# A change to a kernel

A Trainium2 kernel in Tile. Each change is traced through the code before it is run; then its result is given, and at the end why.

## The inputs

From the reference program:

~~~python
D_MODEL = 1024
BATCH = 1
SEQ = 512
DEPTH = 1
HEAD_DIM = 128
DN_HEADS = D_MODEL // 256
DN_WIDTH = DN_HEADS * HEAD_DIM
CONV_WIDTH = 4
CHUNK = 64
SWA_GROUPS = ((128, 1), (512, 4), (2048, 16))
N_GROUPS = 3
SWA_HEADS = D_MODEL // 256
SWA_WIDTH = SWA_HEADS * HEAD_DIM
ROPE_DIM = HEAD_DIM // 4
ROPE_THETA = 500000.0
N_BRANCHES = 2
EPS = 1e-6
NEG_INF = -1e30
IN_SIZES = (3 * DN_WIDTH, DN_WIDTH, DN_HEADS, DN_HEADS,
            N_GROUPS * SWA_WIDTH, N_GROUPS * SWA_WIDTH, N_GROUPS * SWA_WIDTH, SWA_WIDTH,
            N_BRANCHES * D_MODEL)
IN_COLS = sum(IN_SIZES)
DEPTH_2 = 2
N_MEM = 256
GRID_W = 64
Q_BLOCK = 128
NEG_INF_2 = -1e30
D_FF = 2816
MLA_HEADS = 8
MLA_Q_LORA = 256
MLA_KV_LORA = 128
MLA_NOPE = 64
MLA_ROPE = 32
MLA_QK = MLA_NOPE + MLA_ROPE
MLA_V = 64
ROPE_THETA_2 = 10000.0
SWA_HEADS_2 = 4
SWA_KV_HEADS = 2
SWA_GROUP = SWA_HEADS_2 // SWA_KV_HEADS
SWA_DH = 64
SWA_WINDOW = 128
NA_HEADS = 4
NA_DH = 64
NA_KR = 8
NA_KC = 16
MEM_HEADS = 4
def setup_inputs(seed=0):
    out = dict(first_inputs(seed))
    for name, value in second_inputs(seed + 1).items():
        if name != "x":
            out[name + "_2"] = value
    return out
def setup_inputs(seed=0):
    import zlib
    import numpy as np
    out = dict(_drawn_inputs(seed))
    spreads = {}
    factors = {'norm_w': 3.901,
     'dn_dt_bias': 8.0,
     'dn_norm_w': 5.719,
     'q_norm_w': 8.0,
     'k_norm_w': 8.0,
     'ffn1_norm_2': 4.515,
     'mla_q_norm_2': 6.844,
     'mla_kv_norm_2': 3.129,
     'mla_q_gain_2': 6.515,
     'mla_k_gain_2': 6.236,
     'swa_q_gain_2': 8.0,
     'swa_k_gain_2': 8.0,
     'swa_sink_2': 6.525,
     'na_q_gain_2': 8.0,
     'na_k_gain_2': 8.0,
     'mem_norm_x_2': 8.0,
     'mem_norm_m_2': 8.0,
     'mem_q_gain_2': 8.0,
     'mem_k_gain_2': 8.0,
     'ffn2_norm_2': 7.004}
    for name, (base, spread) in spreads.items():
        noise = np.random.default_rng([zlib.crc32(name.encode()), seed]).standard_normal(out[name].shape)
        drawn = base * np.exp(spread * noise) if base else spread * noise
        out[name] = __import__('jax').numpy.asarray(drawn.astype(out[name].dtype))
    for name, factor in factors.items():
        out[name] = (out[name] * factor).astype(out[name].dtype)
    return out
~~~

## The kernel

This version passes the check below. Parts that the changes do not touch are left out, as marked.

~~~python
from contextlib import ExitStack
import numpy as np
import concourse.bass as bass
import concourse.tile as tile
from concourse import mybir
F32 = mybir.dt.float32
F32R = mybir.dt.float32r
BF16 = mybir.dt.bfloat16
AF = mybir.ActivationFunctionType
OP = mybir.AluOpType
AX = mybir.AxisListType
T = 512
D = 1024
KD = D // 128
# ... lines 15 to 17 left out
HFF = NFF // 2
EPS = 1e-6
NEG = -1e30
CH = 2176
# ... lines 22 to 26 left out
def _chunks(w, width):
    return np.stack([_ktile(w[:, i:i + width]) for i in range(0, w.shape[1], width)])
class Packer:
    def __init__(self):
        self.parts, self.at, self.n = [], {}, 0
    def add(self, name, a):
        a = np.asarray(a, np.float32).reshape(128, -1)
        self.at[name] = (self.n, a.shape[1])
# ... lines 35 to 37 left out
        return np.ascontiguousarray(np.concatenate(self.parts, axis=1))
# ... lines 39 to 51 left out
    parts = []
# ... lines 53 to 65 left out
    same = (a[:, None] // 64) == (a[None, :] // 64)
    parts = [np.where(same & (a[:, None] <= a[None, :]), 0.0, NEG)]
# ... lines 68 to 95 left out
def prep(I):
    I = {k: np.asarray(v) for k, v in I.items()}
    A = {}
# ... lines 99 to 105 left out
    for l in range(L2):
# ... lines 107 to 110 left out
        for n, d in (("mla", 64), ("swa", 64), ("na", 64), ("mem", 64)):
            for s in "qk":
# ... lines 113 to 117 left out
                else:
                    c = np.concatenate([g, g])
                p.add(f"{n}{s}g{l}", c[:, None])
        p.add(f"sink{l}", _rows(I["swa_sink_2"][l]))
    A["cst"] = p.array()
    P0 = p
    t = I["conv_w"][0][:, 0, :]
    p = Packer()
    p.add("conv", t.T.reshape(12, 128, 4).transpose(1, 0, 2))
    p.add("alog", _rows(np.tile(I["dn_a_log"][0], 4)))
    p.add("dt", _rows(np.tile(I["dn_dt_bias"][0], 4)))
    p.add("dng", _rows(I["dn_norm_w"][0]))
    p.add("qg", _rows(I["q_norm_w"][0].reshape(-1)))
    p.add("kg", _rows(I["k_norm_w"][0].reshape(-1)))
    a = np.arange(128)
    same = (a[:, None] // 64) == (a[None, :] // 64)
# ... lines 134 to 138 left out
    cc = np.concatenate([c, c], 1).reshape(128, 4, 32)
    ss = np.concatenate([-s, s], 1).reshape(128, 4, 32)
    p.add("cos", cc)
    p.add("sin", ss)
# ... lines 143 to 147 left out
    p.add("cos", np.concatenate([c, c], 1).reshape(4, 128, 32).transpose(1, 0, 2))
    p.add("sin", np.concatenate([-s, s], 1).reshape(4, 128, 32).transpose(1, 0, 2))
    A["c2"] = p.array()
    P2 = p
    w = I["w_in"][0]
    ba = np.zeros((D, 128), np.float32)
    ba[:, :8] = w[:, 2048:2056]
    A["w_ba"] = _ktile(ba)
    A["w_qkv"] = _chunks(w[:, :1536], 256)
    A["w_dnz"] = _chunks(w[:, 1536:2048], 256)
    o = 2056
    sw = w[:, o:o + 4608].reshape(D, 3, 3, 4, 128).transpose(0, 3, 1, 2, 4).reshape(D, 4608)
    A["w_swa"] = _chunks(sw, 256)
    o += 4608
    A["w_swz"] = _chunks(w[:, o:o + 512], 256)
    o += 512
    A["w_gate"] = _chunks(w[:, o:o + 2048], 256)
    A["w_bdn"] = _chunks(I["w_branch_dn"][0], 512)
    A["w_bsw"] = _chunks(I["w_branch_swa"][0], 512)
    A["w_out"] = _chunks(I["w_out"][0], 256)
    for l in range(L2):
        for n in ("ffn1", "ffn2"):
            w = I[f"{n}_w_in_2"][l]
            w = np.concatenate([w[:, :FF].reshape(D, NFF, 128), w[:, FF:].reshape(D, NFF, 128)], axis=2).reshape(D, -1)
            A[f"{n}_a{l}"] = _chunks(w, 256)
            w = I[f"{n}_w_out_2"][l]
            A[f"{n}_b{l}"] = np.concatenate([_chunks(w[:FF // 2], 128), _chunks(w[FF // 2:], 128)])
        w = I["w_mix_in_2"][l]
        A[f"mixq{l}"] = _ktile(w[:, :256])
        A[f"mixkv{l}"] = _ktile(w[:, 256:384])
        sq = w[:, 416:672].reshape(D, 4, 64)[:, [0, 2, 1, 3]].reshape(D, 256)
        za = np.concatenate([w[:, 384:416], sq, w[:, 672:928]], axis=1)
        A[f"mixA{l}"] = _chunks(za, 272)
        A[f"mixN{l}"] = _chunks(w[:, 928:], 256)
        w = I["mla_w_uq_2"][l]
        A[f"uq{l}"] = np.stack([_ktile(w[:, :384]), _ktile(w[:, 384:])])
        A[f"ukv{l}"] = I["mla_w_ukv_2"][l].reshape(128, 2, 4, 2, 64).transpose(1, 0, 3, 2, 4).reshape(2, 128, 512)
        w = I["w_mix_out_2"][l]
# ... lines 186 to 193 stand in the diff
    return A, (P0.at, P1.at, P2.at)
class Prog:
    def __init__(self, ctx, tc, A, at, O):
        self.tc, self.nc, self.A, self.at, self.O = tc, tc.nc, A, at, O
        P = lambda n, b, **k: ctx.enter_context(tc.tile_pool(name=n, bufs=b, **k))
        self.p_c = P("c", 1)
        self.p_w = P("w", 4)
        self.p_x = P("x", 4)
        self.p_h = P("h", 9)
        self.p_r = P("r", 1)
        self.p_b = P("b", 9)
        self.p_s = P("s", 4)
        self.ctx = ctx
        self.scope = None
        PS = bass.MemoryType.PSUM
        self.q_acc = P("acc", 3, space=PS)
        self.q_s = P("ss", 2, space=PS)
        self.q_t = P("st", 3, space=PS)
        self.due, self.clock, self.bg = [], 0, []
        self.room(768, raw=3, k=1, p=3, pt=2)
    def room(self, width, **pools):
        if self.scope:
            self.scope.close()
        self.scope = self.ctx.enter_context(ExitStack())
        self.width = width
        for name, bufs in pools.items():
            setattr(self, f"p_{name}", self.scope.enter_context(self.tc.tile_pool(name=f"{name}{width}", bufs=bufs)))
    def start(self):
        self.cst = self.const("cst", self.at[0])
        self.ident = self.c("ident")
        self.ones = self.c("ones")
        self.half = self.p_c.tile([128, 1], F32, name="half")
        self.nc.vector.memset(self.half, -0.5)
    def later(self, n, fn, *a):
        self.due.append((self.clock + n, len(self.due), fn, a))
    def tick(self, steps=1):
        self.clock += 1
        while True:
            run = [d for d in self.due if d[0] <= self.clock]
            if not run:
                break
            d = min(run, key=lambda d: d[0])
            self.due.remove(d)
            d[2](*d[3])
        for _ in range(steps):
            self.step()
    def step(self):
        while self.bg:
            try:
                next(self.bg[0])
                return True
            except StopIteration:
                self.bg.pop(0)
        return False
    def flush(self):
        while self.due:
            self.tick(0)
        while self.step():
            pass
    def const(self, name, at, pool=None):
        n = self.A[name].shape[1]
        t = (pool or self.p_c).tile([128, n], F32, name=name, tag=name)
        self.nc.sync.dma_start(t, self.A[name])
        return t, at
    def c(self, name, src=None):
        t, at = src or self.cst
        o, n = at[name]
        return t[:, o:o + n]
    def b(self, dt=F32):
        return self.p_b.tile([128, 512], dt, name="b", tag="b")
    def p(self):
        return self.p_p.tile([128, self.width], F32, name="p", tag="p")
    def pt(self, dt=F32):
        return self.p_pt.tile([128, self.width], dt, name="pt", tag="pt")
    def x4(self, dt=F32R):
        return self.p_x.tile([128, 4, 512], dt, name="x", tag="x")
    def h(self, dt=F32):
        return self.p_h.tile([128, 4, 512], dt, name="h", tag="h")
    def acc(self):
        return self.q_acc.tile([128, 512], F32, name="acc", tag="acc")
    def ss(self):
        return self.q_s.tile([128, 512], F32, name="ss", tag="ss")
    def st(self):
        return self.q_t.tile([128, 512], F32, name="st", tag="st")
# ... lines 278 to 284 stand in the diff
        per = k if k * c <= CH // 2 else -(-k // 2)
# ... lines 286 to 293 stand in the diff
                s = slice(i * m // parts, (i + 1) * m // parts)
                nc.scalar.activation(h[:, s], r[:, s], AF.Copy)
                low.tensor_tensor(l[:, s], r[:, s], h[:, s].bitcast(F32), op=OP.subtract)
            hi += [h[:, o:o + c] for o in range(0, m, c)]
            lo += [l[:, o:o + c] for o in range(0, m, c)]
        return hi, lo
    def split(self, src, hi, lo, scale=None):
        nc = self.nc
        if scale is None:
            nc.scalar.activation(hi, src, AF.Copy)
            nc.vector.tensor_tensor(lo, src, hi.bitcast(F32), op=OP.subtract)
        else:
            nc.scalar.activation(hi, src, AF.Copy, scale=scale)
            nc.vector.scalar_tensor_tensor(lo, src, scale, hi.bitcast(F32), op0=OP.mult, op1=OP.subtract)
    def gemm_f(self, ps, wh, wl, c0, c1, x, first=True, last=True):
        mm = self.nc.tensor.matmul
        n = len(x)
        for k, (xh, xl) in enumerate(x):
            a, b = wh[k][:, c0:c1], wl[k][:, c0:c1]
            mm(ps, a, xh, start=first and k == 0, stop=False)
            mm(ps, a, xl, start=False, stop=False)
            mm(ps, b, xh, start=False, stop=last and k == n - 1)
    def gemm_f2(self, pa, pb, wh, wl, c0, x, late=1):
        mm = self.nc.tensor.matmul
        n = len(x)
        for ks in (range(n - late), range(n - late, n)):
            for ps, c in ((pa, c0), (pb, c0 + 128)):
                for k in ks:
                    a, b = wh[k][:, c:c + 128], wl[k][:, c:c + 128]
                    mm(ps, a, x[k][0], start=k == 0, stop=False, skip_group_check=True)
                    mm(ps, a, x[k][1], start=False, stop=False, skip_group_check=True)
                    mm(ps, b, x[k][0], start=False, stop=k == n - 1, skip_group_check=True)
    def gemm_t(self, ps, x, sel, wh, wl, c0, c1, ks=None):
        mm = self.nc.tensor.matmul
        n = len(x)
        part = dict(skip_group_check=True) if ks else {}
        for k in ks or range(n):
            a, b = sel(x[k][0]), sel(x[k][1])
            mm(ps, a, wh[k][:, c0:c1], start=k == 0, stop=False, **part)
            mm(ps, a, wl[k][:, c0:c1], start=False, stop=False, **part)
            mm(ps, b, wh[k][:, c0:c1], start=False, stop=k == n - 1, **part)
    def turn(self, ps, src, n=4):
        for i in range(n):
            self.nc.tensor.transpose(ps[:, i * 128:(i + 1) * 128], src(i), self.ident)
    def rsqrt(self, out, ms, scale, eps=EPS):
        n = ms.shape[1]
        self.nc.vector.tensor_scalar(out, ms, scale, eps, op0=OP.mult, op1=OP.add)
        self.nc.gpsimd.tensor_tensor(out, out, self.half.to_broadcast([128, n]), op=OP.pow)
    def norm_split(self, xt, gain, out=None, n=T, parts_first=False):
        return Norm(self, xt, gain, out, n, parts_first)
    def col_sums(self, acc, sels):
        ps = self.st()
        for i, s in enumerate(sels):
            self.nc.tensor.matmul(ps[:, i:i + 1], s(acc), self.ones[:, 0:1], start=True, stop=True)
        return ps[:, :len(sels)]
    def row_ps(self, cols):
        ps = self.ss()
        for i in range(4):
            self.nc.tensor.matmul(ps[:, i * 128:(i + 1) * 128], cols[:, i:i + 1].to_broadcast([128, 128]),
                                  self.ident, start=True, stop=True)
        return ps
    def row(self, cols, R=None):
        ps = self.row_ps(cols)
        if R is None:
            R = self.p_r.tile([128, 512], F32, name="R", tag="R")
        self.nc.scalar.activation(R, ps, AF.Copy)
        return R
    def piped(self, items, lag=2):
        n = len(items)
        for i in range(n + lag + 1):
            for stage, j in ((1, i - lag), (0, i), (2, i - lag - 1)):
                if 0 <= j < n:
                    items[j][stage]()
            yield
    def pipe(self, items, lag=2, steps=1):
        for _ in self.piped(items, lag):
            self.tick(steps)
class Norm:
    def __init__(self, g, xt, gain, out=None, n=T, parts_first=False):
        self.g, self.acc, self.parts, self.n = g, None, [], n
        for k in range(KD):
            if out is None and k % 4 == 0:
                hi, lo = g.x4(), g.x4()
            xh, xl = out[k] if out else (hi[:, k % 4], lo[:, k % 4])
# ... lines 378 to 385 left out
    def add(self, acc, x, scale, engine=None):
        g, nc = self.g, self.g.nc
        sq = g.b()[:, :self.n]
# ... lines 389 to 394 left out
        (engine or nc.gpsimd).tensor_tensor(acc, acc, sq, op=OP.add)
        return acc
    def cols(self, extra=()):
        if self._rc is None:
            g = self.g
            sels = [nat(i) for i in range(self.n // 128)] + list(extra)
            self._rc = g.p_s.tile([128, 8], F32, name="rc", tag="rc", bufs=3)[:, :len(sels)]
            g.rsqrt(self._rc, g.col_sums(self.acc, sels), 1.0 / D)
        return self._rc
# ... lines 404 to 407 left out
def nat(i):
    return lambda t: t[:, i * 128:(i + 1) * 128]
# ... lines 410 to 413 left out
def bc(col, n):
    return col[:, :, None].to_broadcast([128, col.shape[1], n])
def tview(xt):
    return lambda k: xt[k // 4][:, k % 4]
def hs(h):
    return slice(h * 128, (h + 1) * 128)
def v3(t):
    return t.rearrange("p (h i) -> p h i", h=4)
def first_block(g):
    nc, A = g.nc, g.A
    xt = [g.h(), g.h()]
    X = tview(xt)
# ... lines 426 to 430 left out
    norm = g.norm_split(X, g.c("norm_w"), parts_first=True)
# ... lines 432 to 434 left out
    C = lambda n: g.c(n, c1)
# ... lines 436 to 450 left out
    def rates():
        rc = norm.cols([mod4(i) for i in range(4)])
        R = norm.row()
# ... lines 454 to 457 left out
        ps = g.st()
# ... lines 459 to 469 left out
        nc.scalar.activation(cv(T2), cv(T2), AF.Ln, bias=1.0)
# ... lines 471 to 473 left out
        ps = g.st()
# ... lines 475 to 479 left out
    qkv, sums = {}, {}
    def conv_tile(ps, which, h):
# ... lines 482 to 491 left out
        if which < 2:
            sq = g.b()
# ... lines 494 to 508 left out
    S = {}
# ... lines 510 to 544 left out
        ps = g.ss()
# ... lines 546 to 552 left out
        ps = g.ss()
# ... lines 554 to 578 left out
    for n, which in enumerate((0, 1, 2)):
        qkv[which] = g.h()
        for half in range(2):
            wh, wl = nw if n == 0 and half == 0 else g.chunk3(A["w_qkv"][which * 2 + half], 8, 1, nc.gpsimd)
# ... lines 583 to 591 left out
    rc, R = norm.cols(), norm.row()
# ... lines 593 to 600 left out
        ps = g.st()
        g.turn(ps, lambda h: N[:, hs(h)])
        nc.vector.tensor_tensor(v3(Ts[p]), v3(ps), CB("M1"), op=OP.mult)
        nc.vector.tensor_tensor(v3(Ts[p]), v3(Ts[p]), idb, op=OP.add)
        nc.gpsimd.tensor_tensor(v3(Us[p]), v3(N), CB("M1T"), op=OP.mult)
        nc.gpsimd.tensor_tensor(v3(Us[p]), v3(Us[p]), idb, op=OP.add)
# ... lines 607 to 615 left out
        ps = packed(g.ss(), b)
# ... lines 617 to 619 left out
    def inv_tu(p, b):
        X = Xs.pop(p)
# ... lines 622 to 648 left out
    for _ in inverse():
# ... lines 650 to 654 left out
        ps = g.ss()
# ... lines 656 to 661 left out
    def scan():
        St = None
        for p in range(4):
# ... lines 665 to 670 left out
            for c in range(2):
# ... lines 672 to 674 left out
                first, last = p == 0 and c == 0, p == 3 and c == 1
# ... lines 676 to 687 left out
                if not last:
                    pss = g.ss()
# ... lines 690 to 697 left out
                    nc.tensor.matmul(pso[r, hs(h)], S["at"][r, p, hc(h)], vn[r, hs(h)], start=first and h == 0, stop=True, skip_group_check=True)
                yield
            sq = g.b()
# ... lines 701 to 713 left out
        ps = g.st()
# ... lines 715 to 717 left out
    for half in range(2):
        wh, wl = g.chunk3(A["w_dnz"][half], 8)
        for p in range(4):
# ... lines 721 to 724 left out
            zv = z.rearrange("p (h d) -> p h d", h=2)
# ... lines 726 to 731 left out
    for half in range(2):
        wh, wl = g.chunk3(A["w_swz"][half], 8)
# ... lines 734 to 748 left out
    R = g.row(rc[:, 4:8])
    swT = g.h()
    def attn_first(hd, q4, k4, v4):
# ... lines 752 to 754 left out
        for r in range(4):
# ... lines 756 to 759 left out
            P = g.p()
# ... lines 761 to 780 left out
    gain = {0: C("qg").rearrange("p (g d) -> p g d", g=3), 1: C("kg").rearrange("p (g d) -> p g d", g=3)}
# ... lines 782 to 807 left out
    def place(ys, blocks, qk):
        for j in qk:
            hd, i = blocks[j]
            ps = g.st()
            g.turn(ps, lambda r: ys[r // 2].rearrange("p (r b d) -> p r b d", r=2, b=2)[:, r % 2, j])
            nc.scalar.activation(heads[hd][i // 3][:, i % 3], ps, AF.Copy)
    for ci in range(18):
        wh, wl = g.chunk3(A["w_swa"][ci], 8)
# ... lines 816 to 819 left out
        qk = [j for j in range(2) if blocks[j][1] < 6]
# ... lines 821 to 838 left out
    parts = {}
    def branch(i, src):
        hi, lo = g.h(F32R), g.h(F32R)
        for k in range(4):
            g.split(src[:, k], hi[:, k], lo[:, k])
        parts[i] = [(hi[:, k], lo[:, k]) for k in range(4)]
    sig = []
    for m in range(8):
        wh, wl = g.chunk3(A["w_gate"][m], 8)
# ... lines 848 to 863 left out
    for half in range(2):
        wd = g.chunk3(A["w_bdn"][half], 4)
        ws = g.chunk3(A["w_bsw"][half], 4)
        for j in range(4):
# ... lines 868 to 875 left out
            if j == 0:
                hi, lo = g.x4(), g.x4()
            mh, ml = hi[:, j], lo[:, j]
            g.split(a, mh, ml)
            merged.append((mh, ml))
    xt = [g.h(), g.h()]
    X = tview(xt)
    for k in range(KD):
        nc.sync.dma_start(X(k), A["x"][k])
    for m in range(4):
        wh, wl = g.chunk3(A["w_out"][m], 8)
        pa, pb = g.acc(), g.acc()
        g.gemm_f2(pa, pb, wh, wl, 0, merged, 2 if m == 0 else 1)
        for j, ps in enumerate((pa, pb)):
            xk = X(2 * m + j).rearrange("p (l r) -> p l r", r=4)
            nc.vector.tensor_tensor(xk, xk, ps.rearrange("p (r l) -> p l r", r=4), op=OP.add)
    return xt
def ffn(g, name, l, xt, x, row, done=None):
    nc, A = g.nc, g.A
    X = tview(xt)
    wa, wb = A[f"{name}_a{l}"], A[f"{name}_b{l}"]
    for half in range(2):
        hh, hl = [g.h(F32R) for _ in range(3)], [g.h(F32R) for _ in range(3)]
        hv = [(hh[f // 4][:, f % 4], hl[f // 4][:, f % 4]) for f in range(HFF)]
        for f in range(HFF):
            wh, wl = g.chunk3(wa[half * HFF + f], 8)
            pg, pu = g.acc(), g.ss()
            g.gemm_f2(pg, pu, wh, wl, 0, x) if half == 0 and f == 0 else (
                g.gemm_f(pg, wh, wl, 0, 128, x), g.gemm_f(pu, wh, wl, 128, 256, x))
            R = row()
# ... lines 906 to 910 left out
            g.split(t, *hv[f])
            g.tick()
        for d in range(KD):
            wh, wl = g.chunk3(wb[half * KD + d], HFF)
            cuts = (0, 256, T) if done and half and d == KD - 1 else (0, T)
            for c in map(slice, cuts, cuts[1:]):
                ps = g.ss()[:, c]
                g.gemm_f(ps, wh, wl, 0, 128, [(a[:, c], b[:, c]) for a, b in hv])
                nc.vector.scalar_tensor_tensor(X(d)[:, c], ps, 0.5, X(d)[:, c], op0=OP.mult, op1=OP.add)
                if done and half:
                    done(d, c)
            g.tick()
class Attn:
    def __init__(self, g, nh, d, qT, kT, v, o, window=None, bias=None, sink=None, done=None, by_head=False, per=1, order=None):
        self.g, self.nh, self.d, self.qT, self.kT, self.v, self.o = g, nh, d, qT, kT, v, o
        self.window, self.bias, self.sink, self.done, self.by_head = window, bias, sink, done, by_head
        self.st, self.per, self.step = {}, per, nh // per
        self.order = order
    def items(self):
        if self.order:
            st = lambda f, *a: (lambda: f(*a))
            o = self.order
            return [(st(self.scores2, i, o[j], o[j + 1]) if j % 2 == 0 else (lambda: None), st(self.turn, i, h), st(self.values, i, h))
                    for i in range(4) for j, h in enumerate(o)]
        order = [(h, i) for h in range(self.nh) for i in range(4)] if self.by_head else [(i, h) for i in range(4) for h in range(self.nh // self.per)]
        return [tuple((lambda f, a=a, b=b: (lambda: f(a, b)))(f) for f in (self.scores, self.turn, self.values)) for a, b in order]
    def tile_head(self, a, b):
        return (b, a) if self.by_head else (a, b)
    def scores(self, a, b):
        g, nc = self.g, self.g.nc
        i, h = self.tile_head(a, b)
        n_in = 4 if self.by_head else self.nh
        lo, hi = self.window(i)
        n = hi - lo
        if b == 0:
            self.st[a] = g.small(32)
# ... lines 947 to 962 stand in the diff
            nc.vector.tensor_tensor_reduce(P[:, :w], s, self.bt(h, lo, hi), -1.0,
                                           self.sink[:, h:h + 1] if self.sink is not None else 3e38, OP.add, OP.min, mx)
            nc.scalar.activation(P[:, :w], P[:, :w], AF.Exp, scale=-1.0, bias=mx, accum_out=l)
        else:
            nc.vector.tensor_reduce(mx, s.rearrange("p (j k) -> p j k", j=per) if per > 1 else s, axis=AX.X, op=OP.max, negate=True)
            for j in range(per):
                c = slice(j * w, (j + 1) * w)
                nc.scalar.activation(P[:, c], s[:, c], AF.Exp, bias=mx[:, j:j + 1], accum_out=l[:, j:j + 1])
        self.st[a, b] = P
    def scores2(self, i, h0, h1):
        g, nc = self.g, self.g.nc
        lo, hi = self.window(i)
        w = (hi - lo) * 128
        if h0 == self.order[0]:
            self.st[i] = g.small(32)
            self.bt = self.bias(i)
        m, n_in = self.st[i], self.nh
        ss = [g.ss()[:, :w] for h in (h0, h1)]
        qk = [(self.qT(h, i), [t[:, lo * 128:hi * 128] for t in self.kT(h)]) for h in (h0, h1)]
        for a, b in ((0, 0), (0, 1), (1, 0)):
            for s, (q, k) in zip(ss, qk):
                nc.tensor.matmul(s, q[a], k[b], start=a + b == 0, stop=a == 1)
        for s, h in zip(ss, (h0, h1)):
            P = g.p()
            mx, l = m[:, h:h + 1], m[:, n_in + h:n_in + h + 1]
            nc.vector.tensor_tensor_reduce(P[:, :w], s, self.bt(h, lo, hi), -1.0,
                                           self.sink[:, h:h + 1] if self.sink is not None else 3e38, OP.add, OP.min, mx)
            nc.scalar.activation(P[:, :w], P[:, :w], AF.Exp, scale=-1.0, bias=mx, accum_out=l)
            self.st[i, h] = P
    def turn(self, a, b):
        g, nc = self.g, self.g.nc
        i, h = self.tile_head(a, b)
        lo, hi = self.window(i)
        n = (hi - lo) * self.per
        P = self.st.pop((a, b))
        t = g.st()
        g.turn(t, lambda k: P[:, hs(k)], n)
        PT = g.pt()
        if self.per > 1:
            nc.vector.tensor_copy(PT[:, :n * 128], t[:, :n * 128])
        else:
            nc.scalar.activation(PT[:, :n * 128], t[:, :n * 128], AF.Copy)
        self.st[a, b] = PT
    def values(self, a, b):
# ... lines 1007 to 1009 left out
        lo, hi = self.window(i)
        PT = self.st.pop((a, b))
# ... lines 1012 to 1014 left out
        for j in range(self.per):
            c, hj = (b + j * self.step) * d, h + j * self.step
            for k in range(n):
                nc.tensor.matmul(self.pso[:, c:c + d], PT[:, hs(j * n + k)], self.v(lo + k, hj), start=k == 0, stop=k == n - 1)
        if b < n_in // self.per - 1:
            return
        m = self.st.pop(a)
        l = m[:, n_in:2 * n_in]
        r = m[:, 2 * n_in:3 * n_in]
        if self.sink is not None:
            nc.vector.tensor_tensor(r, m[:, :n_in], self.sink, op=OP.subtract)
            nc.scalar.activation(r, r, AF.Exp)
# ... lines 1027 to 1030 left out
        nc.vector.tensor_tensor(o if self.by_head else hv(o), hv(self.pso[:, :n_in * d]), bc(r, d), op=OP.mult)
        if self.done:
            self.done(a)
class Latent:
    def __init__(self, g, q, k, v):
        self.g, self.q, self.k, self.v, self.st = g, q, k, v, {}
        self.acc, self.o = None, None
    def items(self):
        return [tuple((lambda f=f, h=h, n=n: f(h, n)) for f in (self.scores, self.turn, self.values)) for h in range(8) for n in range(4)]
    def scores(self, h, i):
        g, nc = self.g, self.g.nc
        if (h % 2, i) == (0, 0):
            self.st["m", h // 2] = g.small(16)
        m, n = self.st["m", h // 2], 2 * i + h % 2
        mx, l = m[:, n:n + 1], m[:, 8 + n:9 + n]
        s = g.ss()
        nc.tensor.matmul(v3(s), self.q[h // 4][:96, i, hs(h % 4)], self.k[h // 4][:96, :, hs(h % 4)], start=True, stop=True)
        P = g.p()
        nc.vector.tensor_reduce(mx, s, axis=AX.X, op=OP.max, negate=True)
        self.last = nc.scalar.activation(P, s, AF.Exp, bias=mx, accum_out=l)
        self.st[h, i] = P
# ... lines 1052 to 1058 left out
        hi, lo = g.pt(F32R), g.pt(F32R)
        g.split(t, hi, lo)
        self.st["t", h, n] = hi, lo
    def values(self, h, n):
# ... lines 1063 to 1066 left out
        ps = self.ps[:, i * 256:i * 256 + 256]
        P = self.st.pop(("t", h, n))
# ... lines 1069 to 1080 left out
        if h % 2:
# ... lines 1082 to 1088 left out
            sq = g.b()
# ... lines 1090 to 1094 left out
    def out(self, gain):
        g, nc = self.g, self.g.nc
        rc = g.small(4)
        g.rsqrt(rc, g.col_sums(self.acc, [nat(i) for i in range(4)]), 1.0 / 512)
        ps = g.row_ps(rc)
        hi, lo, parts = g.h(F32R), g.h(F32R), []
        for k in range(4):
            o = self.o[:, k]
            nc.vector.tensor_tensor(o, o, ps, op=OP.mult)
            parts.append((hi[:, k], lo[:, k]))
            g.split(o, *parts[-1], gain[:, k:k + 1])
        return parts
def near(i):
    return max(i - 1, 0), min(i + 2, 4)
def head_norm(g, z, nh, d):
    nc = g.nc
    sq = g.b()[:, :nh * d]
    zv, sv = z.rearrange("p (h d) -> p h d", h=nh), sq.rearrange("p (h d) -> p h d", h=nh)
    m = g.small(2 * nh)
    nc.scalar.activation(sq, z, AF.Square)
    nc.vector.reduce_sum(m[:, :nh], sv, axis=AX.X)
    g.rsqrt(m[:, nh:2 * nh], m[:, :nh], 1.0 / d)
    nc.vector.tensor_tensor(zv, zv, bc(m[:, nh:2 * nh], d), op=OP.mult)
# ... lines 1118 to 1121 left out
def rope_tables(g, c2, l, s, tab):
    gain = g.c(f"mla{s}r{l}")
# ... lines 1124 to 1138 left out
class MemKV:
    def __init__(self, g, l):
        nc, A = g.nc, g.A
        self.g, self.l = g, l
        hl = g.x4(), g.h(F32R)
        part = lambda t, k: t[:, k // 2, (k % 2) * 256:(k % 2) * 256 + 256]
        def X(k):
            if k % 2 == 0:
                self.raw = g.b()
                nc.sync.dma_start(self.raw, A["mem"][:, k * 256:(k + 2) * 256])
            return self.raw[:, (k % 2) * 256:(k % 2) * 256 + 256]
        views = {}
        self.norm = g.norm_split(lambda k: views.setdefault(k, X(k)) if k not in views else views[k], g.c(f"mem_norm_m{l}"),
                                 out=[(part(hl[0], k), part(hl[1], k)) for k in range(KD)], n=256)
        self.k, self.v = g.b(), g.b()
    def project(self, kv):
        g, nc, z = self.g, self.g.nc, self.v if kv else self.k
        wh, wl = g.chunk3(g.A[f"memkv{self.l}"][kv], 8)
# ... lines 1157 to 1166 left out
        ps = g.st()
        g.turn(ps, lambda n: self.k[:, (n % 2) * 256 + (n // 2) * 128:(n % 2) * 256 + (n // 2) * 128 + 128])
        self.kT = g.b(F32R), g.b(F32R)
        g.split(ps, *self.kT)
def mixer(g, l, xt, c2):
    nc, A = g.nc, g.A
    X = tview(xt)
    norm = g.norm_split(X, g.c(f"mix_norm{l}"))
# ... lines 1175 to 1179 left out
    def latent(k, ps, gain):
        sq = g.b()
# ... lines 1182 to 1184 left out
    wh, wl = g.chunk3(A[f"mixq{l}"], 8)
    pa, pb = g.acc(), g.acc()
    g.gemm_f2(pa, pb, wh, wl, 0, x)
    gain = g.c(f"mlaq{l}")
# ... lines 1189 to 1191 left out
    wh, wl = g.chunk3(A[f"mixkv{l}"], 8)
    ps = g.acc()
    g.gemm_f(ps, wh, wl, 0, 128, x)
    latent(2, ps, g.c(f"mlakv{l}"))
    rc = g.p_s.tile([128, 8], F32, name="rc", tag="rc", bufs=3)
    ps = g.st()
# ... lines 1198 to 1202 left out
        ps = g.st()
# ... lines 1204 to 1216 left out
    zs = g.h()
    nw = g.chunk3(A[f"mixA{l}"][0], 8)
    for c in range(2):
        wh, wl = nw
# ... lines 1221 to 1234 left out
    def turned(z, c, hi, lo, gain=None):
        ps = g.st()
# ... lines 1237 to 1243 left out
    gain = g.c(f"grp_out_gain{l}")
    parts, turns = {}, []
    def group(name, o, i, k0):
        m, sq = g.small(2), g.b()
# ... lines 1248 to 1254 left out
    def group_turn(name, o, i, k0):
# ... lines 1256 to 1258 left out
        ps = g.st()
        g.turn(ps, lambda c: o[:, i, hs(c)], 2)
        for k in range(2):
            y, hl = ps[:, hs(k)], parts[name][k]
            if name == "na":
                y = y.rearrange("p (c r) -> p c r", r=8)
                hl = [t.rearrange("p (r c) -> p c r", r=8)[:, 16 * i:16 * i + 16] for t in hl]
            else:
                hl = [t[:, hs(i)] for t in hl]
            g.split(y, *hl, gain[:, k0 + k:k0 + k + 1])
    half = lambda t, hb: t[hb * 64:hb * 64 + 64]
# ... lines 1270 to 1284 left out
        ps = g.st()
# ... lines 1286 to 1305 left out
        ps = g.st()
# ... lines 1307 to 1314 left out
    ks = g.small(4)
    uw = {}
    def queries(hh, i):
        if i == 0:
            mq[hh] = g.x4(F32) if hh else g.h()
            uw["q"] = g.chunk3(A[f"uq{l}"][hh], 2)
        wq, q = uw["q"], mq[hh]
        y = g.b()[:, :384]
        ps = g.acc()
        g.gemm_t(ps[:, :384], cq, nat(i), *wq, 0, 384)
        nc.scalar.activation(y, ps[:, :384], AF.Copy, scale=fc[:, i:i + 1])
        head_norm(g, y, 4, 96)
        rope(g, h4(y)[:, :, 64:], tq, i, 4)
        g.later(3, heads_out, y, q, i, True)
    def keys(hh, i):
# ... lines 1330 to 1338 left out
        ps = g.acc()
# ... lines 1340 to 1342 left out
        kv = h4(y)
        ps = g.acc()
        g.gemm_t(ps[:, :256], ckv, nat(i), *wkv, 0, 256)
        nc.scalar.activation(kv[:, :, :64], h4(ps[:, :256]), AF.Copy, scale=fc[:, 4 + i:5 + i])
        sq, m = g.b()[:, :256], g.small(8)
# ... lines 1348 to 1351 left out
        nc.vector.tensor_tensor(kv[:, :, :64], kv[:, :, :64], bc(m[:, 4:8], 64), op=OP.mult)
        nc.vector.tensor_tensor(kv[:, :, 64:], kk[:, i:i + 1].to_broadcast([128, 4, 32]), bc(m[:, 4:8], 32), op=OP.mult)
        g.later(3, heads_out, y, k, i, False)
    def mla_prep(items):
        for f, hh, i in items:
            f(hh, i)
            yield
    g.bg.append(mla_prep([(queries, 0, i) for i in range(4)]))
    for c in range(3):
        wh, wl = nw
        for j in range(2):
            if c < 2 and j == 1:
                nw = g.chunk3(A[f"mixN{l}"][c + 1], 8)
            ps = g.acc()
            g.gemm_f(ps, wh, wl, j * 128, j * 128 + 128, x)
            y = g.b()
            nc.scalar.activation(y.rearrange("p (c r) -> p c r", r=8), by_col(ps), AF.Copy)
            g.later(2, na_tile, c, j, y)
            if c == 1 and j == 0:
                g.bg.append(g.piped(swa.items()))
            g.tick(5)
    def out_proj(name):
        w, x = A[f"mixo_{name}{l}"], parts[name]
        n = 8 // len(x)
        for m in range(KD // n):
            wh, wl = g.chunk3(w[m], len(x))
            for j in range(n):
                ps, d = g.ss(), n * m + j
                g.gemm_f(ps, wh, wl, j * 128, j * 128 + 128, x)
                nc.vector.tensor_tensor(X(d), X(d), ps, op=OP.add)
                yield
    def na_bias(j):
        lo, hi = near(j)
# ... lines 1385 to 1388 left out
    g.bg.append(mla_prep([(f, hh, i) for f, hh in ((keys, 0), (queries, 1), (keys, 1)) for i in range(4)]))
    g.bg.append(out_proj("swa"))
    nq, nk = g.h(F32R), g.x4()
    gn = gain_col(g, "na", l, 0.125)
    g.tick()
    for c in range(2):
        f = turned if c == 0 else lambda *a: g.later(1, turned, *a)
        f(zn, c, nq[:, c], nq[:, 2 + c], gn)
        f(zn, 2 + c, nk[:, c], nk[:, 2 + c])
    na = Attn(g, 4, 64, lambda h, i: tuple(half(nq[:, c + h // 2, hs(i)], h % 2) for c in (0, 2)),
              lambda h: [half(nk[:, c + h // 2], h % 2) for c in (0, 2)],
              lambda t, h: znv[:, t, h * 64:(h + 1) * 64], lambda j: zn[:, j, :256],
              near, na_bias, None, lambda i: g.later(1, group, "na", zn, i, 6), order=(0, 1, 2, 3))
    g.pipe(na.items())
    while g.step():
        pass
    def rest():
        yield
        split_values(1)
        for n, t in enumerate(turns):
            g.later(1 + n, group_turn, *t)
        for _ in range(20):
            yield
        yield from out_proj("na")
    split_values(0)
    g.bg.append(rest())
    mla = Latent(g, mq, mkk, mv)
    for n, _ in enumerate(g.piped(mla.items(), 3)):
        g.tick()
        if n == 20:
            with g.tc.issue_after(mla.last.ins):
                mem = MemKV(g, l)
    parts["mla"] = mla.out(gain)
# ... lines 1422 to 1483 stand in the diff
def last_norm(g, xt, gain):
    nc = g.nc
    X = tview(xt)
    sums = []
    def done(d, c):
        sq = g.b()
        nc.scalar.activation(sq[:, c], X(d)[:, c], AF.Square)
        if d < KD - 1:
            nc.scalar.activation(X(d), X(d), AF.Copy, scale=gain[:, d:d + 1])
            if sums:
                nc.gpsimd.tensor_tensor(sums[0], sums[0], sq, op=OP.add)
            else:
                sums.append(sq)
            return
        nc.vector.tensor_scalar(X(d)[:, c], X(d)[:, c], gain[:, d:d + 1], None, op0=OP.mult)
        tiles = range(c.start // 128, c.stop // 128)
        ps, rc = g.st(), g.small(2)
        for n, i in enumerate(tiles):
            for t in (sums[0], sq):
                nc.tensor.matmul(ps[:, n:n + 1], t[:, hs(i)], g.ones[:, 0:1], start=t is sums[0], stop=t is sq)
        g.rsqrt(rc, ps[:, :2], 1.0 / D)
        ps, R = g.ss()[:, c], g.b()[:, c]
        for n in range(2):
            nc.tensor.matmul(ps[:, hs(n)], rc[:, n:n + 1].to_broadcast([128, 128]), g.ident, start=True, stop=True)
        nc.scalar.activation(R, ps, AF.Copy)
        for j in range(2):
            for k in range(3):
                nc.vector.tensor_tensor(X(4 * j + k)[:, c], X(4 * j + k)[:, c], ps, op=OP.mult)
            nc.gpsimd.tensor_tensor(X(4 * j + 3)[:, c], X(4 * j + 3)[:, c], R, op=OP.mult)
            nc.sync.dma_start(g.O["out"][4 * j:4 * j + 4, :, c].rearrange("k p t -> p k t"), xt[j][:, :, c])
    return done
def second_block(g, xt):
    nc = g.nc
    X = tview(xt)
    g.room(512, raw=2, k=1, p=5, pt=4)
    c2 = g.const("c2", g.at[2], g.p_k)
    norm = g.norm_split(X, g.c("ffn1_norm0"))
# ... lines 1521 to 1528 stand in the diff
        if l + 1 < L2:
            gg = g.p_s.tile([128, 8], F32, name="gg", tag="gg", bufs=1)
            nc.vector.tensor_tensor(gg, gb, g.c(f"ffn1_norm{l + 1}"), op=OP.mult)
            norm = g.norm_split(X, gg)
            acc2 = None
            for k in range(KD):
                acc2 = norm.add(acc2, X(k), gb[:, k:k + 1])
            x, state = norm.parts, {}
            def row(norm=norm, acc2=acc2, gb=gb, state=state):
                if not state:
                    rc = norm.cols()
                    t = g.small(8)
                    nc.vector.tensor_tensor(t[:, :4], rc, rc, op=OP.mult)
                    nc.vector.tensor_tensor(t[:, :4], t[:, :4], g.col_sums(acc2, [nat(i) for i in range(4)]), op=OP.mult)
                    g.rsqrt(t[:, 4:8], t[:, :4], 1.0 / D)
                    nc.vector.tensor_tensor(t[:, 4:8], t[:, 4:8], rc, op=OP.mult)
                    state["R"] = g.row(t[:, 4:8])
                    ps = g.row_ps(rc)
                    for k in range(KD):
                        nc.vector.scalar_tensor_tensor(X(k), X(k), gb[:, k:k + 1], ps, op0=OP.mult, op1=OP.mult)
                return state["R"]
def body(tc, A, at, O):
    with ExitStack() as ctx:
        g = Prog(ctx, tc, A, at, O)
        second_block(g, first_block(g))
def kernel(**inputs):
    import concourse.bacc as bacc
    from concourse.bass_utils import run_bass_kernel_spmd
    arrays, at = prep(inputs)
    arrays = {f"in_{k}": v for k, v in arrays.items()}
    nc = bacc.Bacc("TRN2", target_bir_lowering=False, num_devices=1)
    A = {k[3:]: nc.dram_tensor(k, v.shape, mybir.dt.from_np(v.dtype), kind="ExternalInput").ap() for k, v in arrays.items()}
    O = {"out": nc.dram_tensor("out_0", (KD, 128, T), F32, kind="ExternalOutput").ap()}
    with tile.TileContext(nc, schedule_with_timeline_sim=True) as tc:
        body(tc, A, at, O)
    r = run_bass_kernel_spmd(nc, [arrays], core_ids=[0])
    y = np.asarray(r.results[0]["out_0"]).reshape(D, T)
    return np.ascontiguousarray(y.T)[None]
~~~

## The check

Each version is built for the chip and then run in the instruction-level simulator with its race detector on. The run must end, and the outputs must be finite and agree with the reference within bounds. A version can fail by a data race, a semaphore race, a deadlock, NaN or inf, wrong values, a read of memory that it has not written, or a refusal by the build. The simulator fills memory that was never written with NaN and refuses most reads of bytes that still belong to an earlier tile. Tile gives a tile its slot at its first write; tiles of one tag take their slots in the order in which the code first writes them, while other ready work may be reordered; a deadlock over slots is found when the kernel is built. The race detector takes semaphore waits and drains, with what follows from them, as order. Queue order serves between TensorE's matmuls and transposes, except in the row-tile case below; on another engine it does not order a compute instruction's write after an earlier compute instruction's read, whatever the distance. It also counts as data races, when nothing orders them, two engines on one PSUM bank and 32-partition quadrant, reads included; two matmuls from different row tiles of one tiling mode into one bank and quadrant; and two Pool instructions in which different Q7 cores both read or both write the same 16 partitions, the cores being counted from each operand's start partition. A wait on an engine's compute instruction covers its earlier compute instructions. Most reads of SBUF or PSUM bytes last written under another tensor's name are refused, padding included.

## Change 1, to the kernel above

~~~diff
--- before.py
+++ after.py
@@ -186,8 +186,10 @@
         A[f"mixo_mla{l}"] = _chunks(w[:512], 256)
         A[f"mixo_swa{l}"] = _chunks(w[512:768], 512)
         A[f"mixo_na{l}"] = _chunks(w[768:], 512)
-        A[f"memq{l}"] = _chunks(I["mem_w_q_2"][l], 256)
-        A[f"memkv{l}"] = _chunks(I["mem_w_kv_2"][l], 256)
+        order = lambda w: w.reshape(D, 4, 64)[:, [0, 2, 1, 3]].reshape(D, 256)
+        A[f"memq{l}"] = _chunks(order(I["mem_w_q_2"][l]), 256)
+        w = I["mem_w_kv_2"][l]
+        A[f"memkv{l}"] = _chunks(np.concatenate([order(w[:, :256]), w[:, 256:]], axis=1), 256)
         A[f"memo{l}"] = _ktile(I["mem_w_o_2"][l])
         A[f"nab{l}"] = _bias_na(I["na_rel_bias_2"][l])
     A = {k: np.ascontiguousarray(v, np.float32) for k, v in A.items()}
@@ -278,7 +280,7 @@
     def small(self, n=32):
         assert n <= 32
         return self.p_s.tile([128, 32], F32, name="s", tag="s", bufs=17)[:, :n]
-    def chunk3(self, ap, k, parts=1, low=None):
+    def chunk3(self, ap, k, parts=1, low=None, into=None):
         nc = self.nc
         low = low or nc.vector
         c = ap.shape[1] // k
@@ -286,8 +288,11 @@
         hi, lo = [], []
         for k0 in range(0, k, per):
             m = min(per, k - k0) * c
-            h = self.p_w.tile([128, CH // 2], F32R, name="wh", tag="wh")
-            l = self.p_w.tile([128, CH // 2], F32R, name="wl", tag="wl")
+            if into:
+                h, l = (t.rearrange("p a b -> p (a b)")[:, k0 * c:k0 * c + m] for t in into)
+            else:
+                h = self.p_w.tile([128, CH // 2], F32R, name="wh", tag="wh")
+                l = self.p_w.tile([128, CH // 2], F32R, name="wl", tag="wl")
             r = self.p_raw.tile([128, CH // 2], F32, name="raw", tag="raw")
             nc.sync.dma_start(r[:, :m], ap[:, k0 * c:k0 * c + m])
             for i in range(parts):
@@ -947,16 +952,11 @@
             self.bt = self.bias(i) if self.bias else None
         m, w, per = self.st[a], n * 128, self.per
         s = g.ss()[:, :per * w]
-        for j in range(per):
-            sj = s[:, j * w:(j + 1) * w]
-            q, k = self.qT(h + j * self.step, i), self.kT(h + j * self.step)
-            if isinstance(q, tuple):
-                k = [t[:, lo * 128:hi * 128] for t in k]
-                nc.tensor.matmul(sj, q[0], k[0], start=True, stop=False)
-                nc.tensor.matmul(sj, q[0], k[1], start=False, stop=False)
-                nc.tensor.matmul(sj, q[1], k[0], start=False, stop=True)
-            else:
-                nc.tensor.matmul(v3(sj), q, k[:, lo:hi], start=True, stop=True)
+        for qi, ki in ((0, 0), (0, 1), (1, 0)):
+            for j in range(per):
+                q, k = self.qT(h + j * self.step, i), self.kT(h + j * self.step)
+                nc.tensor.matmul(s[:, j * w:(j + 1) * w], q[qi], k[ki][:, lo * 128:hi * 128], start=qi + ki == 0, stop=qi == 1,
+                                 skip_group_check=per > 1)
         P = g.p()
         mx, l = (m[:, o + b:o + b + (per - 1) * self.step + 1:self.step] for o in (0, n_in))
         if self.bt:
@@ -1422,62 +1422,116 @@
     mem.project(0)
     mem.project(1)
     g.flush()
-    for _ in out_proj("mla"):
-        pass
-    return mem
-def memory(g, l, xt, mem):
+    return mem, parts["mla"]
+def memory(g, l, xt, mem, mla):
     nc, A = g.nc, g.A
     X = tview(xt)
-    norm = g.norm_split(X, g.c(f"mem_norm_x{l}"))
-    wh, wl = g.chunk3(A[f"memq{l}"][0], 8)
-    qT = g.h(F32R)
+    gain = g.c(f"mem_norm_x{l}")
+    wo = [g.chunk3(A[f"mixo_mla{l}"][m], 4) for m in range(4)]
+    hh = [slice(0, 256), slice(256, 512)]
+    wq = g.h(F32R), g.h(F32R)
+    wqh, wql = g.chunk3(A[f"memq{l}"][0], 8, into=wq)
+    xh, xl = [g.x4(), g.x4()], [g.x4(), g.x4()]
+    x = [(xh[k // 4][:, k % 4], xl[k // 4][:, k % 4]) for k in range(KD)]
+    qT, o, hl = g.h(F32R), g.h(), g.h(F32R)
     gq = gain_col(g, "mem", l, 0.125)
-    def place(i, z):
-        ps = g.st()
+    acc = [None, None]
+    rcs = [g.p_s.tile([128, 8], F32, name="rc", tag="rc", bufs=3) for _ in range(2)]
+    def residual(hf, d):
+        c = hh[hf]
+        ps = (g.acc if hf else g.ss)()[:, c]
+        g.gemm_f(ps, *wo[d // 2], d % 2 * 128, d % 2 * 128 + 128, [(a[:, c], b[:, c]) for a, b in mla])
+        nc.vector.tensor_tensor(X(d)[:, c], X(d)[:, c], ps, op=OP.add)
+        g.split(X(d)[:, c], x[d][0][:, c], x[d][1][:, c], gain[:, d:d + 1])
+        sq = g.b()[:, :256]
+        nc.scalar.activation(sq, X(d)[:, c], AF.Square)
+        if acc[hf] is None:
+            acc[hf] = sq
+        else:
+            nc.gpsimd.tensor_tensor(acc[hf], acc[hf], sq, op=OP.add)
+    zs = {}
+    def products(i, ks):
+        if ks[0] == 0:
+            zs[i] = g.acc()
+        g.gemm_t(zs[i][:, :256], x, nat(i), wqh, wql, 0, 256, ks)
+    def queries(hf):
+        rc = rcs[hf]
+        g.rsqrt(rc[:, 0:2], g.col_sums(acc[hf], [nat(0), nat(1)]), 1.0 / D)
+        nc.vector.tensor_tensor(rc[:, 2:4], rc[:, 0:2], rc[:, 0:2], op=OP.mult)
+        m = g.small(16)
+        for n in range(2):
+            i = 2 * hf + n
+            z, sq = g.b()[:, :256], g.b()[:, :256]
+            nc.scalar.activation(sq, zs[i][:, :256], AF.Square)
+            nc.scalar.activation(z, zs[i][:, :256], AF.Copy)
+            zs[i] = z
+            nc.vector.reduce_sum(m[:, 4 * n:4 * n + 4], sq.rearrange("p (h d) -> p h d", h=4), axis=AX.X)
+            nc.vector.tensor_scalar(m[:, 4 * n:4 * n + 4], m[:, 4 * n:4 * n + 4], rc[:, 2 + n:3 + n], None, op0=OP.mult)
+        g.rsqrt(m[:, 8:16], m[:, 0:8], 1.0 / 64)
+        for n in range(2):
+            zv = zs[2 * hf + n].rearrange("p (h d) -> p h d", h=4)
+            f = m[:, 8 + 4 * n:12 + 4 * n]
+            nc.vector.tensor_scalar(f, f, rc[:, n:n + 1], None, op0=OP.mult)
+            nc.vector.tensor_tensor(zv, zv, bc(f, 64), op=OP.mult)
+    def place(i):
+        z, ps = zs.pop(i), g.st()
         g.turn(ps, lambda hp: z[:, hs(hp)], 2)
         g.split(ps[:, :256].rearrange("p (k t) -> p k t", k=2), qT[:, :2, hs(i)], qT[:, 2:, hs(i)], gq)
-    def query(i, ps):
-        z = g.b()[:, :256]
-        nc.scalar.activation(z, ps[:, :256], AF.Copy, scale=norm.cols()[:, i:i + 1])
-        head_norm(g, z, 4, 64)
-        g.later(2, place, i, z)
-    pss = [g.acc() for i in range(3)]
-    for ks in (range(6), range(6, KD)):
-        for i in range(3):
-            g.gemm_t(pss[i][:, :256], norm.parts, nat(i), wh, wl, 0, 256, ks)
-            if ks[-1] == KD - 1:
-                query(i, pss[i])
-                g.tick()
     half = lambda t, hb: t[hb * 64:hb * 64 + 64]
-    o = g.h()
-    hi, lo = g.h(F32R), g.h(F32R)
     w = {}
     def turned(i):
         ps = g.st()
         g.turn(ps, lambda c: o[:, i, hs(c)], 2)
-        kv = ps[:, :256].rearrange("p (k t) -> p k t", k=2)
-        g.split(kv, hi[:, 0:2, hs(i)], lo[:, 0:2, hs(i)])
-        if i == 1:
-            g.bg.append(out(0))
+        g.split(ps[:, :256].rearrange("p (k t) -> p k t", k=2), hl[:, 0:2, hs(i)], hl[:, 2:4, hs(i)])
     def out(hf):
-        if not w:
-            w["o"] = g.chunk3(A[f"memo{l}"], 2)
-        c = slice(hf * 256, hf * 256 + 256)
-        parts = [(hi[:, k, c], lo[:, k, c]) for k in range(2)]
+        c = hh[hf]
         for k in range(KD):
+            if not w:
+                w["o"] = g.chunk3(A[f"memo{l}"], 2)
             ps = g.acc()[:, :256]
-            g.gemm_f(ps, *w["o"], k * 128, k * 128 + 128, parts)
+            g.gemm_f(ps, *w["o"], k * 128, k * 128 + 128, [(hl[:, n, c], hl[:, 2 + n, c]) for n in range(2)])
             nc.vector.tensor_tensor(X(k)[:, c], X(k)[:, c], ps, op=OP.add)
             yield
-    at = Attn(g, 4, 64, lambda h, i: tuple(half(qT[:, c + h // 2, hs(i)], h % 2) for c in (0, 2)),
-              lambda h: [half(t[:, (h // 2) * 256:(h // 2) * 256 + 256], h % 2) for t in mem.kT],
+    at = Attn(g, 4, 64, lambda h, i: tuple(half(qT[:, c + h % 2, hs(i)], h // 2) for c in (0, 2)),
+              lambda h: [half(t[:, (h % 2) * 256:(h % 2) * 256 + 256], h // 2) for t in mem.kT],
               lambda t, h: mem.v[:, t * 256 + h * 64:t * 256 + h * 64 + 64], lambda i: o[:, i, :256],
               lambda i: (0, 2), None, None, lambda i: g.later(1, turned, i), per=2)
-    ps = g.ss()
-    g.gemm_t(ps[:, :256], norm.parts, nat(3), wh, wl, 0, 256)
-    query(3, ps)
-    g.tick()
-    g.pipe(at.items(), steps=2)
+    items = at.items()
+    first, second = g.piped(items[:4]), g.piped(items[4:])
+    def step(it):
+        next(it, None)
+        g.tick(0)
+    for d in range(KD):
+        residual(0, d)
+    for d in range(2):
+        residual(1, d)
+    for i in (0, 1):
+        products(i, range(KD))
+    queries(0)
+    for d in (2, 3):
+        residual(1, d)
+    for n, d in enumerate(range(4, KD)):
+        if n < 2:
+            place(n)
+        residual(1, d)
+        if n >= 1:
+            step(first)
+    for ks in (range(6), range(6, KD)):
+        for i in (2, 3):
+            products(i, ks)
+            step(first)
+    queries(1)
+    o0 = out(0)
+    for n in range(4):
+        step(first)
+        if n:
+            next(o0, None)
+    for i in (2, 3):
+        place(i)
+        next(o0, None)
+    for n in range(7):
+        step(second)
+        next(o0, None)
     g.flush()
     for _ in out(1):
         pass
@@ -1521,8 +1575,7 @@
     x, row = norm.parts, norm.row
     for l in range(L2):
         ffn(g, "ffn1", l, xt, x, row)
-        mem = mixer(g, l, xt, c2)
-        memory(g, l, xt, mem)
+        memory(g, l, xt, *mixer(g, l, xt, c2))
         norm = g.norm_split(X, g.c(f"ffn2_norm{l}"))
         ffn(g, "ffn2", l, xt, norm.parts, norm.row, None if l + 1 < L2 else last_norm(g, xt, g.c(f"block_norm{l}")))
         gb = g.c(f"block_norm{l}")
~~~

### Trace

1. The diff, in order.
 - `prep`: `order` permutes the 64-column heads to [0, 2, 1, 3] in `memq` and in the key half of `memkv`.
 - `chunk3`: a new `into` writes the split weights into given tiles instead of tags `wh`/`wl`.
 - `Attn.scores`: the loop nest changes to product outside, head inside, all heads in one `ss` tile; `skip_group_check=per > 1`.
 - `mixer` returns `parts["mla"]` instead of running `out_proj("mla")`.
 - `memory`: the MLA projection, norm, queries, attention and output are interleaved by halves; tags `x`, `h`, `b`, `s`, `rc`, `wh`/`wl`, PSUM `acc`, `ss`, `st`.
 - `second_block`: passes the pair through.

2. Head permutation. Is each head found where the code looks? The permuted columns hold heads 0, 2 | 1, 3, so head h lies in block h % 2, half h // 2. The queries read `qT[:, c + h % 2, ...]` with half `h // 2`. The keys read `(h % 2) * 256` with half `h // 2`, and `MemKV` turns pair `n // 2` to columns `(n // 2) * 256`. These agree. The value columns are not permuted, and `mem.v` still uses `h * 64`. Closed.

3. `chunk3` with `into`. For `memq`, k = 8 and c = 256, and 2048 > 1088, so `per` = 4. Trip k0 = 0 takes columns 0:1024 and trip k0 = 4 takes 1024:2048 of a 4 × 512 tile, all 2048 written before `products` reads them. `raw` is still filled by the DMA over `:m`. Closed.

4. Weight slots. Do `wo` and `memo` fit in the 4 slots of `wh`/`wl`? Each `wo[m]` is 4 × 256 = 1024 columns, one slot, so four slots fill. `memo` has c = 1024 and k * c = 2048, hence two slots, taken from `wo[0]` and `wo[1]`. Its first writes come in `out(0)`, after every `residual(1, d)` is issued, so those slots can be released. No cycle.

5. Tag `h`, 9 slots. Live: `xt` 2, MLA parts 2, `wq` 2, `qT`, `o`, `hl` 3, which makes 9. `MemKV`'s own `h` tile ends with `mem.project`, before `memory`. Tag `x`: `xh` 2 and `xl` 2 fill 4 slots; `ffn2`'s norm takes them after `products` ends. Tag `rc`: two of 3. No deadlock shows.

6. PSUM `acc`, 3 slots. `zs[2]` and `zs[3]` are held until `queries(1)`, and `residual(1, ...)` has finished by then. The attention accumulator is the third; its allocation line in `values` is left out, but if it is an `acc` tile, the pattern needs exactly 3 at once, since tile 0 ends before tile 1 starts. Nothing printed exceeds the pool.

7. Step order. `items` has 8 entries (4 tiles, b = 0, 1). `first` has 4 items and lag 2, so 7 steps: three in the residual loop and four among the `products`. `place(0)` and `place(1)` come before its first score; `turned(0)` and `turned(1)` run in the ticks before `next(o0)`. `second` takes its 7 steps after `place(2)` and `place(3)`. `o0` gets 3 + 2 + 7 = 12 calls, enough for 8 yields and the end. Order is sound.

8. Query algebra. The sum of squares of the unscaled `z` is multiplied by rc squared, then by 1/64 with eps, and the root is multiplied by rc. This equals normalising the scaled `z`. `m` columns 0:8 are written before `rsqrt` reads them. Closed.

9. `scores` for the memory attention. Here nh = 4, per = 2, step = 2, w = 256. For b = 0, the heads are 0 and 2. `s = g.ss()[:, :per * w]` is one 2 KiB bank: head 0 writes columns 0:256 and head 2 writes 256:512, over all 128 partitions. By step 2, head 0 reads partitions 0–63 (half 0) and head 2 reads partitions 64–127 (half 1). So the two contract on different row tiles of the array in one 64-row mode. Before the change, heads 0 and 2 had `h % 2` = 0, the same half, hence one row tile.

10. Does anything order those pairs? The stream is (0,0) j=0 rows 0–63, (0,0) j=1 rows 64–127, (0,1) j=0, (0,1) j=1, (1,0) j=0, (1,0) j=1, all into one bank and all four quadrants. Both operands are ready beforehand, and no other engine's instruction stands between the six. Tile gives two TensorE instructions queue order only. The Trainium skill's PSUM page says different row tiles may not access the same bank at the same time, that software must synchronise them, and that the measured outcome is a collision error or silently wrong sums. Disjoint columns do not help, because the rule goes by bank and quadrant. Nothing printed closes this. For b = 1, heads 1 and 3 also lie in halves 0 and 1, so it recurs in every item.

11. Start flags in the same loop. `start=qi + ki == 0` is set for j = 0 and for j = 1. The PSUM page of the Trainium skill says that a starting matmul clears the written bits of the whole bank over its quadrants. Head 2's start thus clears head 0's bits; head 0's (0,1) product then overwrites its main q_hi·k_hi term instead of adding. Head 0's scores keep only the small correction terms. `skip_group_check` silences only the check. The values would be wrong even if the matmuls ran strictly in order.

12. Other users of `scores`. `mixer`'s `na` uses `order`, hence `scores2`, which has a separate bank per head. The `swa` construction is left out, so its operands cannot be judged.

13. Weighing. Steps 2 to 8 close. Step 9's row-tile conflict and step 11's lost partial sum are both certain on every schedule. The conflict is met as the matmuls run, before any output is compared. The forecast is a data race on one PSUM bank, with wrong values behind it.

Verdict before the run: it fails with a data race (chance of passing: 4 in 100).

### Result

The version failed with a data race.

~~~text
PsumBankConflict: PSUM bank conflict (core 0): PE WRITE(ss_12151) and the earlier PE WRITE(ss_12151) both use PSUM bank 3, partitions 0-31, and nothing orders them: the earlier instruction is PE instruction #7246 and engine PE is only synchronized with PE instructions through #7237. PSUM collision: two Tensor Engine matmuls from different row tiles (stationary operands at SBUF partitions 0 and 64, tiling mode 64x128) write the same PSUM bank quadrant (partitions 0-127 and 0-127) without ordering. The PE array runs different row tiles of one tiling mode concurrently; on trn2 this is NRT error 1004 (PSUM_COLLISION) at 4 or more fp32 columns per matmul and silently wrong sums at 1-2 columns.
Prior Instruction I-12152 :  PE Matmult wait:S[Activation_49]>=937 out=[dt.float32@ss_12151_set:[[512, 128], [1, 256]]] in=[dt.float32r@b_11752_set:[[512, 64], [1, 256]], dt.float32r@h_11794_set:[[2048, 64], [1, 128]]] start_tensor_calc=True stop_tensor_calc=False tile_size=(64, 128) tile_position=(0, 0) 
Current Instruction I-12153 :  PE Matmult out=[dt.float32@ss_12151_set+256:[[512, 128], [1, 256]]] in=[dt.float32r@b_11752_set+32768:[[512, 64], [1, 256]], dt.float32r@h_11794_set+131072:[[2048, 64], [1, 128]]] start_tensor_calc=True stop_tensor_calc=False tile_size=(64, 128) tile_position=(64, 0) 
~~~

## Trying a fix

Steps 9 and 10 found it: I-12152 is head 0 at tile position (0, 0), I-12153 head 2 at (64, 0), both in `ss_12151`, bank 3, with PE synchronised only through #7237. Step 11's cleared bits share the cure: one `ss` tile per head, as `scores2` has, keeping the permutation and interleaving.

~~~diff
--- before.py
+++ after.py
@@ -952,10 +952,10 @@
             self.bt = self.bias(i) if self.bias else None
         m, w, per = self.st[a], n * 128, self.per
-        s = g.ss()[:, :per * w]
+        ss = [g.ss()[:, :w] for _ in range(per)]
+        s = ss[0]
         for qi, ki in ((0, 0), (0, 1), (1, 0)):
             for j in range(per):
                 q, k = self.qT(h + j * self.step, i), self.kT(h + j * self.step)
-                nc.tensor.matmul(s[:, j * w:(j + 1) * w], q[qi], k[ki][:, lo * 128:hi * 128], start=qi + ki == 0, stop=qi == 1,
-                                 skip_group_check=per > 1)
+                nc.tensor.matmul(ss[j], q[qi], k[ki][:, lo * 128:hi * 128], start=qi + ki == 0, stop=qi == 1)
         P = g.p()
         mx, l = (m[:, o + b:o + b + (per - 1) * self.step + 1:self.step] for o in (0, n_in))
@@ -965,8 +965,8 @@
             nc.scalar.activation(P[:, :w], P[:, :w], AF.Exp, scale=-1.0, bias=mx, accum_out=l)
         else:
-            nc.vector.tensor_reduce(mx, s.rearrange("p (j k) -> p j k", j=per) if per > 1 else s, axis=AX.X, op=OP.max, negate=True)
             for j in range(per):
                 c = slice(j * w, (j + 1) * w)
-                nc.scalar.activation(P[:, c], s[:, c], AF.Exp, bias=mx[:, j:j + 1], accum_out=l[:, j:j + 1])
+                nc.vector.tensor_reduce(mx[:, j:j + 1], ss[j], axis=AX.X, op=OP.max, negate=True)
+                nc.scalar.activation(P[:, c], ss[j], AF.Exp, bias=mx[:, j:j + 1], accum_out=l[:, j:j + 1])
         self.st[a, b] = P
     def scores2(self, i, h0, h1):
~~~

Each bank now receives one head's three products from one row tile, so the collision goes and no other head's start clears its bits. An item takes both `ss` slots, and both are freed by its own reductions and exponentials, so no slot cycle is expected. The columns of `P`, `mx` and `l` stay the same. The remaining risk is an ordering or slot fault elsewhere in the reworked `memory`, whose attention the first run never completed. Chance of passing: 84 in 100.

The patched version passed the check.

The pass confirms that one bank per head removes the row-tile conflict and that the reworked `memory` builds, runs and gives accepted values; the patched version was not run on a chip. The patch cures the fault, keeping permutation and interleaving. An item now takes both `ss` slots, so the next item's scores must wait for a slot that this item frees. Step 11's lost sum was cured alongside and never tested alone. No other printed place needs mending.

## Why change 1 failed

The rule that decides the case is in the message and on the Trainium skill's PSUM page: matmuls from different row tiles of one tiling mode may not write one bank and quadrant unordered, and queue order is not enough. A chip would be harmed: the page measures error 1004 at 4 or more columns, and these write 256. Earlier, `h % 2` put heads 0 and 2 in one half, so an item's matmuls shared a row tile.

The trace in hindsight. Steps 9 and 10 decided it, from the row tiles and the single bank.

Step 11's second fault follows from the PSUM page, but no run shows it alone. Step 6's attention accumulator rested on a left-out line: "its allocation line in `values` is left out". The patched version's pass shows that the pools of steps 4 to 6 build without deadlock and that the algebra of steps 2 and 8 gives accepted values in the simulator, since the patch touches only `scores`.

To carry over. When a change moves matmul operands to other start partitions or interleaves accumulation groups, check for each PSUM bank and 32-partition quadrant that all matmuls of one tiling mode that write it use one row tile unless a wait or an explicit drain orders them, and that no group's `start` falls inside another open group there.
